# A change to a kernel

A Trainium2 kernel in raw Bass. Each change is traced through the code before it is run; then its result is given, and at the end why.

## The inputs

From the reference program:

~~~python
D_MODEL = 1024
BATCH = 1
SEQ = 256
DEPTH = 2
N_MIXERS = 3
BLOCK = 128
RMS_EPS = 1e-6
SWA_HEADS = 16
SWA_KV_HEADS = 2
SWA_HEAD_DIM = 64
SWA_WINDOW = 128
REL_BUCKETS = 32
REL_MAX_DIST = 128
SB_HEADS = 16
SB_HEAD_DIM = 64
MLA_HEADS = 16
MLA_NOPE_DIM = 64
MLA_ROPE_DIM = 32
MLA_V_DIM = 64
MLA_Q_RANK = 384
MLA_KV_RANK = 256
ROPE_THETA = 10000.0
FFN_DIM = 2816
N_EXPERTS = 8
TOP_K = 2
EXPERT_DIM = 3584
kernel_name = 'hybrid_swa_stickbreak_mla_moe_trunk'
_drawn_inputs = setup_inputs
def setup_inputs(seed: int = 0) -> dict:
    key = jax.random.key(seed)
    ks = jax.random.split(key, 24)
    f32 = jnp.float32
    nA, nB, nC = _n_layers_of(0), _n_layers_of(1), _n_layers_of(2)
    n_dense, n_moe = len(range(0, DEPTH, 2)), len(range(1, DEPTH, 2))
    def w(k, shape, fan_in):
        return jax.random.normal(k, shape, f32) * (fan_in ** -0.5)
    def gain(k, shape):
        return 1.0 + 0.02 * jax.random.normal(k, shape, f32)
    qkv_a = (SWA_HEADS + 2 * SWA_KV_HEADS) * SWA_HEAD_DIM
    mla_down = MLA_Q_RANK + MLA_KV_RANK + MLA_ROPE_DIM
    return {
        'x': jax.random.normal(ks[0], (BATCH, SEQ, D_MODEL), f32),
        'rel_bias': 0.5 * jax.random.normal(ks[1], (REL_BUCKETS, SWA_HEADS), f32),
        'attn_norm': gain(ks[2], (DEPTH, D_MODEL)),
        'ffn_norm': gain(ks[3], (DEPTH, D_MODEL)),
        'final_norm': gain(ks[4], (D_MODEL,)),
        'swa_w_qkv': w(ks[5], (nA, D_MODEL, qkv_a), D_MODEL),
        'swa_b_qkv': 0.02 * jax.random.normal(ks[6], (nA, qkv_a), f32),
        'swa_sinks': 0.5 * jax.random.normal(ks[7], (nA, SWA_HEADS), f32),
        'swa_w_o': w(ks[8], (nA, SWA_HEADS * SWA_HEAD_DIM, D_MODEL), SWA_HEADS * SWA_HEAD_DIM),
        'sb_w_qkv': w(ks[9], (nB, D_MODEL, 3 * SB_HEADS * SB_HEAD_DIM), D_MODEL),
        'sb_w_o': w(ks[10], (nB, SB_HEADS * SB_HEAD_DIM, D_MODEL), SB_HEADS * SB_HEAD_DIM),
        'mla_w_down': w(ks[11], (nC, D_MODEL, mla_down), D_MODEL),
        'mla_q_norm': gain(ks[12], (nC, MLA_Q_RANK)),
        'mla_w_uq': w(ks[13], (nC, MLA_Q_RANK, MLA_HEADS * (MLA_NOPE_DIM + MLA_ROPE_DIM)), MLA_Q_RANK),
        'mla_kv_norm': gain(ks[14], (nC, MLA_KV_RANK)),
        'mla_w_ukv': w(ks[15], (nC, MLA_KV_RANK, MLA_HEADS * (MLA_NOPE_DIM + MLA_V_DIM)), MLA_KV_RANK),
        'mla_w_o': w(ks[16], (nC, MLA_HEADS * MLA_V_DIM, D_MODEL), MLA_HEADS * MLA_V_DIM),
        'ffn_w_gate': w(ks[17], (n_dense, D_MODEL, FFN_DIM), D_MODEL),
        'ffn_w_up': w(ks[18], (n_dense, D_MODEL, FFN_DIM), D_MODEL),
        'ffn_w_down': w(ks[19], (n_dense, FFN_DIM, D_MODEL), FFN_DIM),
        'moe_router': w(ks[20], (n_moe, D_MODEL, N_EXPERTS), D_MODEL),
        'moe_w_gate': w(ks[21], (n_moe, N_EXPERTS, D_MODEL, EXPERT_DIM), D_MODEL),
        'moe_w_up': w(ks[22], (n_moe, N_EXPERTS, D_MODEL, EXPERT_DIM), D_MODEL),
        'moe_w_down': w(ks[23], (n_moe, N_EXPERTS, EXPERT_DIM, D_MODEL), EXPERT_DIM),
    }
def setup_inputs(seed=0):
    import zlib
    import numpy as np
    out = dict(_drawn_inputs(seed))
    spreads = {}
    factors = {'final_norm': 2.872, 'swa_sinks': 5.349}
    for name, (base, spread) in spreads.items():
        noise = np.random.default_rng([zlib.crc32(name.encode()), seed]).standard_normal(out[name].shape)
        drawn = base * np.exp(spread * noise) if base else spread * noise
        out[name] = __import__('jax').numpy.asarray(drawn.astype(out[name].dtype))
    for name, factor in factors.items():
        out[name] = (out[name] * factor).astype(out[name].dtype)
    return out
~~~

## The kernel

This version passes the check below. Parts that the changes do not touch are left out, as marked.

~~~python
from contextlib import ExitStack
import numpy as np
import concourse.bass as bass
from concourse import mybir
F32 = mybir.dt.float32
F32R = mybir.dt.float32r
I32 = mybir.dt.int32
U32 = mybir.dt.uint32
ALU = mybir.AluOpType
ACT = mybir.ActivationFunctionType
AX = mybir.AxisListType
P = 128
SEQ, D = 256, 1024
TB = SEQ // P
DT = D // P
HALF = 512
DH = D // HALF
# ... lines 18 to 21 left out
GROUP = 4
# ... lines 23 to 25 left out
E, EDIM = 8, 3584
BT = HALF // P
QUAD = 32
GROUPS = P // QUAD
CHUNKS = 3
CAP = CHUNKS * QUAD
SPAN = EDIM // GROUPS
# ... lines 33 to 35 left out
SPAN_TILES = SPAN // P
OUT = D // GROUPS
SLOTS = 8
SLOT = EDIM
LOADS = 2 * DT + 2 * GROUPS
LANDED = (16, 32, 48)
LIGHT = (1, 7)
LIGHT_CHUNKS = 2
LIGHT_CAP = LIGHT_CHUNKS * QUAD
HEAVY_BEFORE = E - len(LIGHT)
RANKS = [LIGHT.index(n) + HEAVY_BEFORE if n in LIGHT else n - sum(m < n for m in LIGHT) for n in range(E)]
PASSES = 1 + -(-(SEQ - LIGHT_CAP) // LIGHT_CAP)
assert LIGHT[-1] == E - 1
def chunks(i):
    return CHUNKS if isinstance(i, int) and i % E not in LIGHT else LIGHT_CHUNKS
def ahead_of(i, heavy, light):
    if isinstance(i, int):
        return sum(light if e in LIGHT else heavy for e in range(i))
# ... lines 54 to 61 stand in the diff
SOFT_TOP = 30.0
LATE = 3
NORMS = [("attn_norm", 0), ("ffn_norm", 0), ("attn_norm", 1), ("ffn_norm", 1), ("final_norm", None)]
NORM_ORDER = [(tb, dh) for dh in range(DH) for tb in range(TB)]
HALF_T = DT // 2
# ... lines 67 to 114 left out
C_IDENT, C_TRI, C_BEFORE, C_FLIP, C_IOTA = 0, P, 2 * P, 3 * P, 4 * P
C_DESC = C_IOTA + SEQ
C_TOKEN = C_DESC + E
C_SLOT = C_TOKEN + 3 * TB
# ... lines 119 to 132 left out
    for tb in range(TB):
# ... lines 134 to 155 left out
        self.at, self.fills, self.frees, self.next = {}, [0] * 8, [0] * 8, 0
    def use(self, key, bank=None, counted=True):
        if bank is None:
            bank = self.next
            self.next = (bank + 1) % 8
        self.at[key] = (bank, self.fills[bank], self.frees[bank])
        self.fills[bank] += 1
        self.frees[bank] += counted
LAST = H // GROUP - 1
def plan():
# ... lines 166 to 194 left out
    for tb, bank in enumerate((4, 5)):
        u.use(("wo0", 0, tb), bank)
    u.use(("oT0", 1), 6)
    for tb, bank in enumerate((2, 7)):
# ... lines 199 to 217 left out
    for tb in range(TB):
# ... lines 219 to 234 left out
        for tb in range(TB):
# ... lines 236 to 239 left out
        for tb in range(TB):
            u.use(("wo1", dh, tb), (4, 5, 0, 1)[2 * dh + tb])
    transposed("xT", (2, 3, 6, 7))
    u.use("quad logits", 4)
    u.use("logits", 5)
    u.use("places", 0)
    u.use(("first gather", 0), 1)
    u.use(("first gather", 1), 5)
    u.use("first slots", 7)
    fills, frees = list(u.fills), list(u.frees)
    for kind in ("g", "u"):
        for b in range(2 * CHUNKS):
# ... lines 252 to 257 stand in the diff
    frees = [b - a for a, b in zip(frees, u.frees)]
    return u.at, fills, frees
USES, FILLS, FREES = plan()
SKIPPED = [(kind, b) for kind in ("g", "u") for b in range(2 * LIGHT_CHUNKS, 2 * CHUNKS)] + [("y", 1)]
# ... lines 262 to 268 stand in the diff
    def __init__(self, engine, sem):
        self.engine, self.sem, self.n, self.i, self.each = engine, sem, 0, None, 0
    def mark(self, instruction):
        instruction.then_inc(self.sem, 1)
# ... lines 273 to 275 left out
    def loop(self, i, first, each):
        self.i, self.each = i, each
        self.n -= first * each
# ... lines 279 to 283 left out
def build(nc, a):
    ctx = ExitStack()
    with ctx:
        def sb(name, shape, dt=F32):
            return ctx.enter_context(nc.sbuf_tensor(name, shape, dt))
        def sem(name):
            return ctx.enter_context(nc.semaphore(name))
# ... lines 291 to 332 left out
        item_expert = sb("item_expert", [P, E], I32)
        pcol = sb("pcol", [P, TB, 1])
        top = sb("top", [P, TB, E])
        top_at = sb("top_at", [P, TB, E], U32)
        token = sb("token", [P, TB, 3])
        next_slots = sb("next_slots", [P, 3])
# ... lines 339 to 346 stand in the diff
        split_size = 2 * SPLIT * unit_size
        input_size = 2 * DT * SEQ
        with nc.sbuf_tensor("split_area", [P, split_size + input_size + 6 * HALF], F32R) as split_area:
# ... lines 350 to 367 left out
        before = consts[:, C_BEFORE:C_BEFORE + P]
        flip = consts[:, C_FLIP:C_FLIP + P]
        iota = consts[:, C_IOTA:C_IOTA + SEQ]
# ... lines 371 to 414 left out
        act_up = work[:, 0:CHUNKS * SPAN].rearrange("p (c f) -> p c f", c=CHUNKS)
        w0 = CHUNKS * SPAN
        place = work[:, w0:w0 + TB * CAP].rearrange("p (t s) -> p t s", t=TB)
        w0 += TB * CAP
        x_gained = [work[:, w0 + n * HALF:w0 + (n + 1) * HALF] for n in range(TB)]
        w0 = (SLOTS // 2) * SLOT
        gathered = late_area[:, w0:w0 + DT * CAP].rearrange("p (t s) -> p t s", t=DT)
        w0 = split_size + input_size
        hidden_turned = late_area[:, w0:w0 + CHUNKS * SPAN].rearrange("p (c f) -> p c f", c=CHUNKS)
        y_sb = qT[:, 0:CHUNKS, 0:OUT]
        h_rows = kv_area[:, 0:CHUNKS * OUT].rearrange("p (c n) -> p c n", c=CHUNKS)
        quad_logits = kv_area[:, D:D + SEQ]
        place_back = kv_area[:, D:D + CHUNKS * SEQ].rearrange("p (c s) -> p c s", c=CHUNKS)
        slot_rows = consts[:, C_SLOT:C_SLOT + CHUNKS]
        minus_slot_rows = consts[:, C_SLOT + CHUNKS:C_SLOT + 2 * CHUNKS]
# ... lines 430 to 440 stand in the diff
        hidden_ready = sem("hidden_ready")
        next_rows_ready = sem("next_rows_ready")
        gathered_ready = sem("gathered_ready")
        x_added = sem("x_added")
        place_back_ready = sem("place_back_ready")
# ... lines 446 to 452 left out
        psum_full = [sem(f"psum_full{n}") for n in range(8)]
        psum_free = [sem(f"psum_free{n}") for n in range(8)]
# ... lines 455 to 501 left out
        items_ready = sem("items_ready")
        order_ready = sem("order_ready")
        place_ready = sem("place_ready")
# ... lines 505 to 514 stand in the diff
        stored = sem("stored")
# ... lines 516 to 522 stand in the diff
        def filled(ins, key):
# ... lines 524 to 539 stand in the diff
                full(eng, key)
            else:
                eng.wait_ge(units_used, COUNTED[n])
        def load_used(eng, m, i):
            if m in LOAD_ENDS:
                full(eng, load_end(m, i), i)
            else:
                eng.wait_ge(loads_used, i * LOAD_COUNTED[-1] + LOAD_COUNTED[m])
# ... lines 548 to 558 left out
        def make_high_halves(act, n):
            r, c = n % RAW, narrow.get(n, HALF)
            act.wait_ge(raw_full[r], 16)
            for part, signal in ((0, half_high), (1, high_done)):
                tiles = slice(part * HALF_T // 2, (part + 1) * HALF_T // 2)
                nc.scalar.copy(high[n % SPLIT][:, tiles, 0:c], raw[r][:, tiles, 0:c]).then_inc(signal, 1)
        def make_low_halves(dve, n, halves):
            r, c = n % RAW, narrow.get(n, HALF)
            for part, made, signal in ((0, half_high, half_low), (1, high_done, low_done)):
                dve.wait_ge(made, halves if part == 0 else n + 1)
                tiles = slice(part * HALF_T // 2, (part + 1) * HALF_T // 2)
# ... lines 570 to 576 left out
        def make_low_half(dve, n, part):
# ... lines 578 to 605 left out
        def _(sp):
            for tb in range(TB):
                sp.dma_start(x[:, tb, :], a["x"][0, tb * P:(tb + 1) * P, :]).then_inc(x_loaded[tb], 16)
            def load(n, dst, src):
                if n >= RAW:
                    sp.wait_ge(low_done, n - RAW + 1)
                sp.dma_start(dst, src).then_inc(raw_full[n % RAW], 16)
            def row_half(n, w, k, c0, c1):
                r0 = k * HALF_T * P
# ... lines 615 to 624 left out
            def quarters(n, w, c0):
                for k in range(2):
                    for dh in range(DH):
                        m, r0, lo = n + DH * k + dh, k * HALF_T * P, c0 + dh * HALF
                        load(m, raw[m % RAW][:, :, :],
                             w[r0:r0 + HALF_T * P, lo:lo + HALF].rearrange("(t p) n -> p t n", p=P))
            def rows(n, w, r0, r1):
# ... lines 632 to 637 left out
            sp.dma_start(consts[:, P:C_COLS], a["consts"][:, P:C_COLS]).then_inc(consts_loaded, 16)
            deep_half(AT["q0"] + 2, w, HALF)
            sp.wait_ge(rows_stored, 16)
            sp.dma_start(hankel,
                         bass.AP(bias_dram, 1, [[1, P], [2 * WINDOW, H], [1, WINDOW]])).then_inc(hankel_loaded, 16)
            deep_half(AT["q0"] + 3, w, HALF + SEQ)
            quarters(AT["wo0"], a["swa_w_o"][0], 0)
            for kind, b in block_order(FFN_BLOCKS):
# ... lines 646 to 648 left out
                else:
                    (rows if kind == "down" else columns)(AT[("ffn", kind, b)], a["ffn_w_" + kind][0], lo, hi)
# ... lines 651 to 655 left out
            def slot_clear(m):
                if m < SLOTS // 2:
                    last = -(-(m + 1) * SLOT // unit_size)
                    sp.wait_ge(low_done, N_MOE - RAW + last)
                else:
                    full(sp, ("wo1", 0 if m == SLOTS // 2 else DH - 1, TB - 1))
            def expert_loads(e, i):
                for m in range(LOADS):
                    if m >= SLOTS:
                        load_used(sp, m - SLOTS, 0 if i is None else i)
                    elif i is None:
                        slot_clear(m)
                    else:
                        load_used(sp, m - SLOTS + LOADS, i - 1)
                    slot, arrived = slots[m % SLOTS], load_full[m % SLOTS]
                    if m < 2 * DT:
                        kind, t = ("gate", "up")[m // DT], m % DT
                        src = a["moe_w_" + kind][0][bass.ds(e, 1), t * P:(t + 1) * P, :].rearrange("o d f -> (o d) f")
                        sp.dma_start(slot, src).then_inc(arrived, 16)
                        continue
                    w = a["moe_w_down"][0][bass.ds(e, 1), :, :].rearrange("o (p r) d -> (o p) (r d)", p=P)
                    c0 = (m - 2 * DT) * SLOT
                    sp.dma_start(slot, w[:, c0:c0 + SLOT]).then_inc(arrived, 16)
            def expert_of(n):
                return sp.value_load(item_expert[0:1, n], min_val=0, max_val=E - 1)
            expert_loads(0, None)
            sp.wait_ge(order_ready, 1)
            for n in range(1, E):
                expert_loads(expert_of(slice(n, n + 1)), n)
            sp.wait_ge(items_ready, 1)
            items = sp.value_load(n_items[0:1, 0:1], min_val=E, max_val=PASSES * E)
            with sp.If(items > E):
# ... lines 688 to 696 stand in the diff
                        sp.wait_ge(half_scaled, 1)
                    else:
                        sp.wait_ge(h_ready, TB * GROUPS * (len(NORMS) - 1 - LATE) + DH * tb + dh + 1)
                    cols = slice(dh * HALF, (dh + 1) * HALF)
                    sp.dma_start(a["out"][0, tb * P:(tb + 1) * P, cols], h[:, tb, cols]).then_inc(stored, 16)
            sp.wait_ge(stored, 16 * TB * DH)
        @block.gpsimd
        def _(pool):
# ... lines 705 to 707 left out
            nc.gpsimd.affine_select(out=ident, in_=ones[:, :], compare_op=ALU.is_equal, fill=0.0, base=0, pattern=[[-1, P]],
                                    channel_multiplier=1).then_inc(ident_set, 1)
            nc.gpsimd.memset(minus_ones, -1.0).then_inc(ones_set, 1)
            taken(pool, "bias rows")
# ... lines 712 to 727 left out
            taken(pool, "columns")
# ... lines 729 to 733 left out
            nc.gpsimd.tensor_tensor(router[:, :, 0:E], router[:, :, 0:E],
                                    gains[3].unsqueeze(2).to_broadcast([P, DT, E]), ALU.mult).then_inc(router_ready, 1)
            for n in range(FT):
                pool.wait_ge(fail_ready, n + 1)
                if n >= 2:
                    for half in range(2):
                        full(pool, ("z", n - 2, half))
                nc.gpsimd.tensor_copy(fail_high[n % 2], soft[n % 2]).then_inc(fail_high_ready, 1)
# ... lines 742 to 749 stand in the diff
                for c in range(CHUNKS):
# ... lines 751 to 774 stand in the diff
            def load_gain(k):
                name, layer = NORMS[k]
                row = a[name].rearrange("(o d) -> o d", o=1) if layer is None else a[name][layer:layer + 1]
                if k > LATE:
                    act.wait_ge(h_ready, TB * GROUPS * (k - LATE))
# ... lines 780 to 784 left out
            def added(name):
                return lambda tb, dh: taken(act, (name, dh, tb))
# ... lines 787 to 809 left out
            def late_norm(k, name, unit, next_table, between=None):
                added = lambda tb, dh: taken(act, (name, dh, tb))
# ... lines 812 to 947 left out
            def sticks(c):
                for half in range(2):
                    p = full(act, ("z", c, half))
                    freed(nc.scalar.activation(stick[c][:, half, :], p[:, 0:3 * P], ACT.Exp), ("z", c, half))
# ... lines 952 to 978 left out
            def routed_part(j):
                b = full(act, ("xT", j))
                freed(nc.scalar.copy(routed[:, 2 * j:2 * j + 2, :].rearrange("p t s -> p (t s)"), b), ("xT", j))
# ... lines 982 to 985 left out
            nc.scalar.activation(picks[:, 5, :], picks[:, 4, :], ACT.Exp).then_inc(gap_exp, 1)
            nc.scalar.preload_act_table(ACT.Silu)
            def item(i):
# ... lines 989 to 995 stand in the diff
                    p = full(act, ("y", 1), i)
                    freed(nc.scalar.copy(y_sb[:, 2, :], p[:, 0:OUT]), ("y", 1))
            b = full(act, ("first gather", 0))
            freed(nc.scalar.copy(gathered[:, 0:4, :], b[:, 0:4 * CAP].rearrange("p (t s) -> p t s", t=4)), ("first gather", 0))
            for n in range(E - 1):
                item(n)
            act.wait_ge(items_ready, 1)
            items = act.value_load(n_items[0:1, 0:1], min_val=E, max_val=PASSES * E)
            with act.Fori(E - 1, items) as i:
                item(i)
# ... lines 1006 to 1016 left out
        def _(dve):
# ... lines 1018 to 1024 left out
            def add_to_x(key, tb, dh, i=None, scale=None):
                b = full(dve, key, i)
                part = x[:, tb, dh * HALF:(dh + 1) * HALF]
                if scale is None:
                    ins = V.tensor_tensor(part, part, b, ALU.add)
                else:
                    ins = V.scalar_tensor_tensor(part, b, scale, part, ALU.mult, ALU.add)
                freed(ins, key)
# ... lines 1033 to 1036 left out
            def norm(k, name=None, unit=None):
# ... lines 1038 to 1047 left out
                def scaled(tb, quarters=range(GROUPS)):
                    for q in quarters:
                        rows, gain = [v.rearrange("p (t q f) -> p q t f", q=GROUPS, f=QUAD)[:, q, :, :]
                                      for v in (x[:, tb, :], gain_row[:, :])]
                        V.scalar_tensor_tensor(h[:, tb, q * OUT:(q + 1) * OUT].rearrange("p (t f) -> p t f", f=QUAD), rows,
                                               rstd[:, k, tb:tb + 1], gain, ALU.mult, ALU.mult).then_inc(h_ready, 1)
# ... lines 1054 to 1077 left out
            def input_part_low(name, j):
                inputs[0] += 1
                dve.wait_ge(input_high_ready, inputs[0])
                part = slice(2 * j, 2 * j + 2)
# ... lines 1082 to 1092 left out
            def row_scales(k, unit=None):
# ... lines 1094 to 1100 left out
                V.tensor_tensor(diagonal, ident.unsqueeze(1).to_broadcast([P, TB, P]),
                                rstd[:, k, :].unsqueeze(2).to_broadcast([P, TB, P]), ALU.mult).then_inc(diagonal_ready, 1)
# ... lines 1103 to 1153 left out
            V.tensor_scalar(minus_sinks[:, :].rearrange("p (g f j) -> p g f j", g=H // GROUP, f=2),
                            sinks[:, :].rearrange("p (g j f) -> p g f j", g=H // GROUP, f=2),
                            -1.0, None, ALU.mult).then_inc(minus_sinks_ready, 1)
            spread_scales(0)
            b = full(dve, "columns")
            V.tensor_scalar(first_biases[:, :], b[:, 0:2], SCALE, None, ALU.mult).then_inc(first_biases_ready, 1)
# ... lines 1160 to 1170 left out
            def biased(g):
# ... lines 1172 to 1174 left out
                for kind, c0, c1 in (("s1", 0, 2 * P), ("s0", 2 * P, 3 * P)):
                    for half in range(2):
                        first = GROUP * g + half
# ... lines 1178 to 1205 left out
            V.tensor_tensor(qT[:, 0:2, :], b.rearrange("p (t s) -> p t s", t=2), by_token(spread),
                            ALU.mult).then_inc(first_queries_ready, 1)
# ... lines 1208 to 1248 left out
            for kind, b in block_order(FFN_BLOCKS):
                if whole_depth(("ffn", kind, b)):
                    for c in range(2):
                        cols = slice(c * HALF, (c + 1) * HALF)
                        n = AT[("ffn", kind, b)] + c
                        if kind == "gate":
                            halves_added(("fg", b, c), n, f_gate[:, cols])
                            gate = f_gate[:, cols].rearrange("p (t s) -> p t s", t=2)
                            V.tensor_tensor(gate, gate, by_token(spread), ALU.mult).then_inc(gate_scaled, 1)
                        else:
# ... lines 1259 to 1262 left out
                            V.tensor_tensor(f_prod[:, cols], f_silu[:, cols], f_up[:, cols], ALU.mult).then_inc(prod_ready, 1)
# ... lines 1264 to 1285 left out
                elif kind == "down" and b < FFN_BLOCKS - 2:
                    ffn_low(b + 1)
                    if b == 1:
                        V.tensor_scalar(mask_scale[:, :], ident, -MASKED, None, ALU.mult).then_inc(masks_ready, 1)
# ... lines 1290 to 1293 left out
            for j in range(FT // 2):
                if j >= 2:
                    sums = head_sums[j % 2]
                    halves_added(("q1", j), AT["q1"] + j, sums)
                    V.scalar_tensor_tensor(qT[:, 2 * j:2 * j + 2, :], sums.rearrange("p (t s) -> p t s", t=2), SCALE,
                                           by_token(spread), ALU.mult, ALU.mult).then_inc(heads_ready, 1)
# ... lines 1300 to 1306 left out
            def keys_scaled(j):
                V.tensor_tensor(kT[:, 2 * j:2 * j + 2, :], head_sums[j % 2].rearrange("p (t s) -> p t s", t=2),
                                by_token(spread), ALU.mult).then_inc(heads_ready, 1)
# ... lines 1310 to 1360 left out
            def link(ins):
                steps.mark(ins)
                steps.settle()
# ... lines 1364 to 1375 left out
            freed(V.tensor_tensor(logits, b[:, 0:TB * E].rearrange("p (t e) -> p t e", t=TB), wide(rstd[:, 3, :]), ALU.mult),
                  "logits")
            taken(dve, "logits")
            for tb in range(TB):
                ins = V.max(top[:, tb, :], logits[:, tb, :])
            link(ins)
            for tb in range(TB):
                ins = V.max_index(top_at[:, tb, :], top[:, tb, :], logits[:, tb, :])
            link(ins)
            link(V.tensor_copy(R[2], top_at[:, :, :]))
            V.tensor_tensor(K[4], top[:, :, 1], top[:, :, 0], ALU.subtract).then_inc(gap_ready, 1)
            expert = iota[:, 0:E].unsqueeze(1).to_broadcast([P, TB, E])
            for n, chosen in ((0, R[1]), (1, R[4])):
                ins = V.tensor_tensor(chosen, expert, R[2][:, :, n:n + 1].to_broadcast([P, TB, E]), ALU.is_equal)
            link(ins)
# ... lines 1391 to 1393 left out
            link(V.scalar_tensor_tensor(first_posm, b[:, 0:TB * E].rearrange("p (t e) -> p t e", t=TB), 1.0, R[6],
                                        ALU.add, ALU.mult))
            for tb in range(TB):
                ins = V.tensor_scalar(place[:, tb, :], iota[:, 1:CAP + 1], first_posm[:, tb, 0:1], None, ALU.is_equal)
            ins.then_inc(place_ready, 1)
            last_scaled[2]()
            def at_pass(n):
                return slice(n % E, n % E + 1) if isinstance(n, int) else bass.ds(n & (E - 1), 1)
            def choose(e):
                steps.mark(V.tensor_copy(pcol[:, :, :], posm[:, :, e]))
                steps.settle()
                for tb in range(TB):
                    ins = V.tensor_scalar(place[:, tb, :], iota[:, 1:CAP + 1], pcol[:, tb, :], None, ALU.is_equal)
# ... lines 1407 to 1411 left out
            def slots_spread():
                steps.settle()
                for j in range(GROUPS):
# ... lines 1415 to 1430 stand in the diff
                choose_weights(at_pass(i + 1))
                p = full(dve, "next", i)
                freed(V.tensor_copy(next_slots[0:CAP, :], p[0:CAP, 0:3]), "next")
                taken(dve, "next", i)
                slots_spread()
                for c in range(CHUNKS):
                    V.scalar_tensor_tensor(next_row[c][:, :], next_sum[:, c, 0:1], float(GROUPS), quarter[:, c:c + 1],
                                           ALU.mult, ALU.add).then_inc(next_rows_ready, 1)
                for b in range(2 * chunks(i)):
                    p = full(dve, ("u", b), i)
                    taken(dve, ("g", b), i)
                    weight = slot_sum[:, b // 2, 1:2]
                    hidden_part = by_rows_of_down(swiglu_part(b))
                    freed(V.scalar_tensor_tensor(hidden_part, from_bank(p), weight, hidden_part, ALU.mult, ALU.mult), ("u", b))
                    taken(dve, ("u", b), i)
                    V.transpose(hidden_turned[:, b // 2, b % 2 * PART:(b % 2 + 1) * PART],
                                swiglu_part(b)).then_inc(hidden_ready, 1)
                dve.wait_ge(rows_gathered, i * (16 * CHUNKS) + 16 * CHUNKS)
# ... lines 1449 to 1461 stand in the diff
                V.tensor_tensor(part, part, bank[:, first:first + 2, 0:OUT], ALU.add).then_inc(x_added, 1)
            def items_ordered():
                link(V.scalar_tensor_tensor(order_key[:, :], by_expert[:, 2 * TB, :], float(E), tie, ALU.mult, ALU.subtract))
                link(V.tensor_tensor(item_at[:, :, :], order_key[:, :].unsqueeze(1).to_broadcast([P, E, E]),
                                     order_key[:, :].unsqueeze(2).to_broadcast([P, E, E]), ALU.is_gt))
                link(V.tensor_reduce(order_rank[:, :], item_at[:, :, :], axis=AX.X, op=ALU.add))
                link(V.tensor_tensor(item_at[:, :, :], order_rank[:, :].unsqueeze(1).to_broadcast([P, E, E]),
                                     rank_row.unsqueeze(2).to_broadcast([P, E, E]), ALU.is_equal))
                rows = [P, 2 * TB + 2, E, E]
                link(V.tensor_tensor(item_parts[:, :, :, :], by_expert[:, :, :].unsqueeze(2).to_broadcast(rows),
                                     item_at[:, :, :].unsqueeze(1).to_broadcast(rows), ALU.mult))
                link(V.tensor_reduce(by_item[:, :, :], item_parts[:, :, :, :], axis=AX.X, op=ALU.add))
                V.tensor_copy(item_expert[:, :], item_experts).then_inc(order_ready, 1)
                link(V.tensor_tensor(order_key[:, :], item_counts, cap_row, ALU.subtract))
                link(V.tensor_reduce(crowd[:, 0:1], order_key[:, :], axis=AX.X, op=ALU.max))
                for n in range(1, PASSES):
                    V.tensor_scalar(crowd[:, n:n + 1], crowd[:, 0:1], float((n - 1) * LIGHT_CAP), float(E), ALU.is_gt, ALU.mult)
                link(V.memset(crowd[:, PASSES:PASSES + 1], float(E)))
                link(V.tensor_reduce(crowd[:, PASSES + 1:PASSES + 2], crowd[:, 1:PASSES + 1], axis=AX.X, op=ALU.add))
                V.tensor_copy(n_items[:, :], crowd[:, PASSES + 1:PASSES + 2]).then_inc(items_ready, 1)
            V.tensor_copy(by_expert[:, 2 * TB + 1, :], iota[:, 0:E])
            freed(V.tensor_copy(by_expert[:, 2 * TB, :], b[:, TB * E:(TB + 1) * E]), "places")
            taken(dve, "places")
            dve.wait_ge(gap_exp, 1)
            link(V.tensor_scalar(K[6], K[5], 1.0, None, ALU.add))
            link(V.reciprocal(K[7], K[6]))
            link(V.tensor_tensor(K[8], K[5], K[7], ALU.mult))
            link(V.tensor_tensor(R[7], R[1], wide(K[7]), ALU.mult))
            link(V.tensor_tensor(R[8], R[4], wide(K[8]), ALU.mult))
            link(V.tensor_tensor(first_comb, R[7], R[8], ALU.add))
            weights_of(first_comb[:, :, 0:1])
            b = full(dve, ("first gather", 1))
            freed(V.tensor_copy(gathered[:, 4:8, :], b[:, 0:4 * CAP].rearrange("p (t s) -> p t s", t=4)), ("first gather", 1))
            b = full(dve, "first slots")
            freed(V.tensor_copy(next_slots[0:CAP, :], b[0:CAP, 0:3]), "first slots")
            taken(dve, "first slots")
            slots_spread()
# ... lines 1499 to 1505 stand in the diff
                steps.loop(i, E - 1, 7)
# ... lines 1507 to 1513 stand in the diff
                V.tensor_tensor(total_sq[:, tb:tb + 1], sumsq[:, tb, 0:1], sumsq[:, tb, 1:2],
                                ALU.add).then_inc(total_sq_ready, 1)
            def root_inverse(tb):
                dve.wait_ge(root_ready, TB * k + tb + 1)
                V.reciprocal(rstd[:, k, tb:tb + 1], root[:, tb:tb + 1]).then_inc(rstd_ready, 1)
            def half_scaled_here(tb, dh):
                cols = slice(dh * HALF, (dh + 1) * HALF)
                V.scalar_tensor_tensor(h[:, tb, cols], x[:, tb, cols], rstd[:, k, tb:tb + 1], gain_row[:, cols],
                                       ALU.mult, ALU.mult).then_inc(h_ready, 1)
# ... lines 1523 to 1536 left out
            V.tensor_tensor(x_gained[1], x[:, 1, HALF:D], gain_row[:, HALF:D], ALU.mult).then_inc(half_gained, 1)
# ... lines 1538 to 1541 left out
        def _(pe):
            def mm(out, lhsT, rhs, start, stop, **kw):
                return nc.tensor.matmul(out, lhsT, rhs, start=start, stop=stop, **kw)
# ... lines 1545 to 1594 left out
            def tokens(tb):
                return slice(tb * P, (tb + 1) * P)
# ... lines 1597 to 1689 left out
            def keys_and_values_flipped():
# ... lines 1691 to 1693 left out
                for tb in range(TB):
                    ins = mm(b[:, tb * P:(tb + 1) * P], kv_rows[:, tb, 0:KV * HD], flip, tb == 0, tb == TB - 1,
                             skip_group_check=True)
# ... lines 1697 to 1796 left out
            def ffn_down(b):
                n0 = AT[("ffn", "down", b)]
                pe.wait_ge(f_low_ready, b + 1)
                for k in range(end(("ffn", "down", b)) - n0 + 1):
# ... lines 1801 to 1806 left out
                    for tb, s, dh in steps:
                        key = ("fy", dh, tb)
                        first = b == 0 and k == 0 and s == 0
# ... lines 1810 to 1834 left out
            def sb_scores(n):
# ... lines 1836 to 1844 left out
                for half in range(2):
                    diagonal = z[half].rearrange("p (k s) -> p k s", k=TB)[:, :, 0:P]
                    ins = mm(diagonal, mask_scale[:, :], mask_tri[:, :].unsqueeze(1).to_broadcast([P, TB, P]), False, False,
                             skip_group_check=True)
# ... lines 1849 to 1865 left out
            def sb_sums(n):
                pe.wait_ge(fail_high_ready, n + 1)
                pe.wait_ge(fail_low_ready, n + 1)
                for half in range(2):
                    b = bank[:, USES[("z", n, half)][0], :]
                    parts = (fail_high[n % 2][:, half, :], fail_low[n % 2][:, half, :])
# ... lines 1872 to 1933 left out
            for t in range(DT):
# ... lines 1935 to 1937 left out
                ins = mm(b[j * QUAD:(j + 1) * QUAD, 0:SEQ], router[:, t, :], routed[:, t, :], t < 4, t >= 4,
                         skip_group_check=True)
# ... lines 1940 to 1942 left out
            for tb in range(TB):
                ins = mm(b[:, tb * E:(tb + 1) * E], quad_logits[:, tokens(tb)], fold, tb == 0, tb == TB - 1,
                         skip_group_check=True)
# ... lines 1946 to 1953 left out
            def quad(j):
                return slice(j * QUAD, (j + 1) * QUAD)
            def first_gather():
                outs = [begin(pe, ("first gather", part)) for part in range(2)]
                for tb in range(TB):
                    pe.wait_ge(h_ready, GROUPS * (tb + 1))
                    for part in range(2):
                        for n in range(HALF_T):
                            for q in range(GROUPS):
                                c0 = q * OUT + (part * HALF_T + n) * QUAD
                                ins = mm(outs[part][quad(q), n * CAP:(n + 1) * CAP], h[:, tb, c0:c0 + QUAD], place[:, tb, :],
                                         tb == 0 and n == 0, tb == TB - 1, skip_group_check=True)
                        if tb == TB - 1:
                            filled(ins, ("first gather", part))
            def slot_sums(key, i=None):
                b = begin(pe, key, i)
                for tb in range(TB):
                    for c in range(CHUNKS):
                        ins = mm(b[quad(c), 0:3], place[:, tb, quad(c)], token[:, tb, :], tb == 0, tb == TB - 1,
                                 skip_group_check=True)
                filled(ins, key)
# ... lines 1975 to 1980 left out
            def gate_or_up(kind, m0, i):
                def part(b, t, w):
                    key = (kind, b)
                    out = begin(pe, key, i) if t == 0 else bank[:, USES[key][0], :]
                    w = w.rearrange("p (j f r) -> p j f r", j=GROUPS, f=QUAD)
                    for j in range(GROUPS):
                        ins = mm(out[quad(j), 0:PART].rearrange("p (f r) -> p f r", f=QUAD), gathered[:, t, quad(b // 2)],
                                 w[:, j, :, b % 2 * TURNS:(b % 2 + 1) * TURNS], t == 0, t == DT - 1,
                                 skip_group_check=True)
                    if t == DT - 1:
                        filled(ins, key)
                    return ins
                joint, parts = DT if kind == "g" else DT - 2, 2 * chunks(i)
                for t in range(joint):
                    w = load(m0 + t, i)
                    for b in range(parts):
                        ins = part(b, t, w)
                    load_done(ins, m0 + t)
                last = [(t, load(m0 + t, i)) for t in range(joint, DT)]
                for b in range(parts):
                    for t, w in last:
# ... lines 2002 to 2008 stand in the diff
                    order = [(s, c) for s in range(SPAN_TILES) for c in range(chunks(i))]
                    if j == GROUPS - 1:
                        order.sort(key=lambda sc: (min(sc[0], SPAN_TILES // 2 + 1), sc[1] * (sc[0] > SPAN_TILES // 2)))
                    for s, c in order:
                        if s == SPAN_TILES // 2 and w[1] is None:
                            w[1] = load(m + 1, i)
                        n = j * SPAN_TILES + s
                        if n % (BLOCKS // 2) == 0:
                            pe.wait_ge(hidden_ready, ahead_of(i, 2 * CHUNKS, 2 * LIGHT_CHUNKS) + (2 * c + n // (BLOCKS // 2) + 1))
                        first, final = (j, s) == (0, 0), (j, s) == (GROUPS - 1, SPAN_TILES - 1)
                        key = ("y", c // 2)
                        out = begin(pe, key, i) if first and c != 1 else bank[:, USES[key][0], :]
                        cols = slice(c % 2 * OUT, (c % 2 + 1) * OUT)
                        for q in range(GROUPS):
                            part, c0 = divmod(s * D + q * OUT, SLOT)
                            ins = mm(out[quad(q), cols], hidden_turned[:, c, n * QUAD:(n + 1) * QUAD], w[part][:, c0:c0 + OUT],
                                     first and c != 1, final, skip_group_check=True)
                        if final and c > 0:
                            filled(ins, key)
# ... lines 2028 to 2033 stand in the diff
                else:
                    pe.wait_ge(gathered_ready, i * CHUNKS)
                gate_or_up("g", 0, i)
                pe.wait_ge(place_ready, i + 2)
# ... lines 2038 to 2048 stand in the diff
                    for c in range(LIGHT_CHUNKS):
                        for q in range(GROUPS):
                            ins = mm(bank[:, tb * GROUPS + q, 0:OUT], place_back[quad(q), c, tokens(tb)],
                                     y_sb[quad(q), c, :], c == 0, c == LIGHT_CHUNKS - 1, skip_group_check=True)
                    ins.then_inc(scattered, 1)
            keep_clock(("first gather", 1), 1)
# ... lines 2055 to 2057 left out
            slot_sums("first slots")
            for n in range(E - 1):
                item(n, n == 0)
            pe.wait_ge(items_ready, 1)
            items = pe.value_load(n_items[0:1, 0:1], min_val=E, max_val=PASSES * E)
            with pe.Fori(E - 1, items) as i:
                item(i)
            last_scattered(items - 1)
# ... lines 2066 to 2068 left out
def kernel(**inputs):
# ... lines 2070 to 2075 left out
    a = {name: nc.dram_tensor(f"in_{name}", v.shape, F32, kind="ExternalInput").ap() for name, v in arrays.items()}
    a["out"] = nc.dram_tensor("result", (1, SEQ, D), F32, kind="ExternalOutput").ap()
    build(nc, a)
    result = run_bass_kernel_spmd(nc, [{f"in_{name}": v for name, v in arrays.items()}], core_ids=[0])
    return result.results[0]["result"]
~~~

## The check

Each version is built for the chip and then run in the instruction-level simulator with its race detector on. The run must end, and the outputs must be finite and agree with the reference within bounds. A version can fail by a data race, a semaphore race, a deadlock, NaN or inf, wrong values, a read of memory that it has not written, or a refusal by the build. The simulator fills memory that was never written with NaN and refuses most reads of bytes that still belong to an earlier tile. The race detector takes semaphore waits and drains, with what follows from them, as order. Queue order serves between TensorE's matmuls and transposes, except in the row-tile case below; on another engine it does not order a compute instruction's write after an earlier compute instruction's read, whatever the distance. It also counts as data races, when nothing orders them, two engines on one PSUM bank and 32-partition quadrant, reads included; two matmuls from different row tiles of one tiling mode into one bank and quadrant; and two Pool instructions in which different Q7 cores both read or both write the same 16 partitions, the cores being counted from each operand's start partition. A wait on an engine's compute instruction covers its earlier compute instructions. Most reads of SBUF or PSUM bytes last written under another tensor's name are refused, padding included.

## Change 1, to the kernel above

~~~diff
--- before.py
+++ after.py
@@ -54,8 +54,6 @@
     return i * light + HEAVY_BEFORE * (heavy - light)
 QKV_TILES = (H + 2 * KV) * HD // P
 OTHERS = QKV_TILES + 2 * DT
-SUMS = 16 * CHUNKS
-SUM_STARTS = 16 * (TB + 1)
 EPS = 1e-6
 SCALE = HD ** -0.5
 MASKED = -1e30
@@ -252,6 +250,8 @@
             u.use((kind, b), b)
         if kind == "g":
             u.use("next", 7)
+    for q in range(GROUPS):
+        u.use(("back", q), q)
     for n in range(2):
         u.use(("y", n), 6 + n)
     fills = [b - a for a, b in zip(fills, u.fills)]
@@ -262,7 +262,9 @@
 SKIPS = [sum(USES[key][0] == b for key in SKIPPED) for b in range(8)]
 LIGHT_FILLS = [n - less for n, less in zip(FILLS, SKIPS)]
 LIGHT_FREES = [n - less for n, less in zip(FREES, SKIPS)]
-IN_LOOP = {"g", "u", "y", "next"}
+def none_back(b, i):
+    return int(b < GROUPS and not (isinstance(i, int) and i == 0))
+IN_LOOP = {"g", "u", "y", "next", "back"}
 def looped(key):
     return (key if isinstance(key, str) else key[0]) in IN_LOOP
 class Steps:
@@ -339,8 +341,6 @@
         next_sum = sb("next_sum", [P, CHUNKS, 3])
         slot_sum = sb("slot_sum", [P, CHUNKS, 3])
         quarter = sb("quarter", [P, CHUNKS])
-        slot_spare = sb("slot_spare", [P, CHUNKS])
-        slot_row = [sb(f"slot_row{c}", [P, 1], I32) for c in range(CHUNKS)]
         slot_token = sb("slot_token", [P, CHUNKS])
         next_row = [sb(f"next_row{c}", [P, 1], I32) for c in range(CHUNKS)]
         n_items = sb("n_items", [P, 1], I32)
@@ -430,11 +430,8 @@
         bank = ctx.enter_context(nc.psum_tensor("bank", [P, 8, HALF], F32))
         bias_dram = nc.dram_tensor("bias_dram", [H, 2 * WINDOW], F32)
         h_dram = nc.dram_tensor("h_dram", [SEQ * GROUPS, OUT], F32)
-        sum_dram = nc.dram_tensor("sum_dram", [(SEQ + CAP) * GROUPS, OUT], F32)
         def whole_rows(dram, r0, r1):
             return dram[r0 * GROUPS:r1 * GROUPS, :].rearrange("(r q) n -> r (q n)", q=GROUPS)
-        def sum_rows(r0, r1):
-            return whole_rows(sum_dram, r0, r1)
         load_full = [sem(f"load_full{n}") for n in range(SLOTS)]
         loads_used = sem("loads_used")
         scattered = sem("scattered")
@@ -505,10 +502,7 @@
         h_stored = sem("h_stored")
         weights_ready = sem("weights_ready")
         rows_gathered = sem("rows_gathered")
-        slots_ready = sem("slots_ready")
         pool_steps = sem("pool_steps")
-        summed = sem("summed")
-        x_back = sem("x_back")
         act_steps = sem("act_steps")
         dve_steps = sem("dve_steps")
         eps_set = sem("eps_set")
@@ -516,7 +510,7 @@
         def begin(pe, key, i=None):
             b, _, n = USES[key]
             if looped(key):
-                pe.wait_ge(psum_free[b], ahead_of(i, FREES[b], LIGHT_FREES[b]) + n)
+                pe.wait_ge(psum_free[b], ahead_of(i, FREES[b], LIGHT_FREES[b]) + (n - none_back(b, i)))
             elif n > 0:
                 pe.wait_ge(psum_free[b], n)
             return bank[:, b, :]
@@ -524,16 +518,13 @@
             ins.then_inc(psum_full[USES[key][0]], 1)
         def full(eng, key, i=None):
             b, n, _ = USES[key]
-            eng.wait_ge(psum_full[b], ahead_of(i, FILLS[b], LIGHT_FILLS[b]) + (n + 1) if looped(key) else n + 1)
+            eng.wait_ge(psum_full[b], ahead_of(i, FILLS[b], LIGHT_FILLS[b]) + (n + 1 - none_back(b, i)) if looped(key) else n + 1)
             return bank[:, b, :]
         def freed(ins, key):
             ins.then_inc(psum_free[USES[key][0]], 1)
         def taken(eng, key, i=None):
             b, _, n = USES[key]
-            eng.wait_ge(psum_free[b], ahead_of(i, FREES[b], LIGHT_FREES[b]) + (n + 1) if looped(key) else n + 1)
-        def results_copied(eng, i):
-            b, _, n = USES["next"]
-            eng.wait_ge(psum_free[b], ahead_of(i + 1, FREES[b], LIGHT_FREES[b]) + n)
+            eng.wait_ge(psum_free[b], ahead_of(i, FREES[b], LIGHT_FREES[b]) + (n + 1 - none_back(b, i)) if looped(key) else n + 1)
         def used(eng, n):
             key = ENDS[n]
             if key is not None:
@@ -688,9 +679,6 @@
                 with sp.Fori(E, items, E) as before_pass:
                     with sp.Fori(0, E) as n:
                         expert_loads(expert_of(bass.ds(n, 1)), before_pass + n)
-            sp.wait_ge(summed, (items - 1) * SUMS + SUM_STARTS)
-            for tb in range(TB):
-                sp.dma_start(x[:, tb, :], sum_rows(tb * P, (tb + 1) * P)).then_inc(x_back, 16)
             for tb in range(TB):
                 for dh in range(DH):
                     if (tb, dh) == (1, 1):
@@ -742,8 +730,6 @@
             for tb in range(TB):
                 pool.wait_ge(h_ready, (tb + 1) * GROUPS)
                 pool.dma_start(whole_rows(h_dram, tb * P, (tb + 1) * P), h[:, tb, :]).then_inc(h_stored, 16)
-                pool.dma_start(sum_rows(tb * P, (tb + 1) * P), x[:, tb, :]).then_inc(summed, 16)
-            pool.dma_start(sum_rows(SEQ, SEQ + CAP), x[0:CAP, 0, :]).then_inc(summed, 16)
             pool.wait_ge(h_stored, 16 * TB)
             def rows_for_next(i):
                 pool.wait_ge(next_rows_ready, i * CHUNKS + CHUNKS)
@@ -751,24 +737,11 @@
                     pool.sem_inc(pool_steps, 1)
                     pool.indirect_dma_start(out=h_rows[:, c, :], out_offset=None, in_=h_dram[:, :],
                                             in_offset=bass.IndirectOffsetOnAxis(next_row[c][:, 0:1], 0)).then_inc(rows_gathered, 16)
-            def results_added(i):
-                pool.wait_ge(slots_ready, i * CHUNKS + CHUNKS)
-                pool.wait_ge(summed, i * SUMS + SUM_STARTS)
-                taken(pool, ("y", 0), i)
-                results_copied(pool, i)
-                for c in range(CHUNKS):
-                    pool.sem_inc(pool_steps, 1)
-                    pool.indirect_dma_start(out=sum_dram[:, :],
-                                            out_offset=bass.IndirectOffsetOnAxis(slot_row[c][:, 0:1], 0),
-                                            in_=y_sb[:, c, :], in_offset=None, compute_op=ALU.add).then_inc(summed, 16)
             for n in range(E - 1):
                 rows_for_next(n)
-                if n < E - 2:
-                    results_added(n)
             pool.wait_ge(items_ready, 1)
             items = pool.value_load(n_items[0:1, 0:1], min_val=E, max_val=PASSES * E)
             with pool.Fori(E - 1, items) as i:
-                results_added(i - 1)
                 rows_for_next(i)
         @block.scalar
         def _(act):
@@ -989,7 +962,6 @@
                 for b in range(2 * chunks(i)):
                     p = full(act, ("g", b), i)
                     freed(nc.scalar.activation(by_rows_of_down(swiglu_part(b)), from_bank(p), ACT.Silu), ("g", b))
-                act.wait_ge(summed, i * SUMS + SUM_STARTS)
                 p = full(act, ("y", 0), i)
                 freed(nc.scalar.copy(y_sb[:, 0:2, :], p.rearrange("p (c n) -> p c n", c=2)), ("y", 0))
                 if chunks(i) == CHUNKS:
@@ -1415,16 +1387,23 @@
                     for c in range(CHUNKS):
                         ins = V.tensor_copy(next_sum[j * QUAD:(j + 1) * QUAD, c, :], next_slots[c * QUAD:(c + 1) * QUAD, :])
                 link(ins)
-            def item(i):
-                dve.wait_ge(summed, i * SUMS + SUM_STARTS)
+            def rows_placed(parts):
+                link(V.tensor_scalar(slot_token[:, :], slot_sum[:, :, 2], -float(SEQ), float(SEQ), ALU.mult, ALU.add))
+                link(V.tensor_tensor(slot_token[:, :], slot_token[:, :], slot_sum[:, :, 0], ALU.add))
+                for c in parts:
+                    ins = V.tensor_scalar(place_back[:, c, :], iota, slot_token[:, c:c + 1], None, ALU.is_equal)
+                ins.then_inc(place_back_ready, 1)
+            def results_added(i):
+                for q in range(GROUPS):
+                    p = full(dve, ("back", q), i).rearrange("p (t n) -> p t n", t=TB)
+                    part = x[:, :, q * OUT:(q + 1) * OUT]
+                    freed(V.tensor_tensor(part, part, p, ALU.add), ("back", q))
+            def item(i, first=False):
+                if not first:
+                    rows_placed(range(chunks(i - 1) if isinstance(i, int) else CHUNKS))
                 link(V.tensor_copy(slot_sum[:, :, :], next_sum[:, :, :]))
-                link(V.tensor_tensor(slot_spare[:, :], slot_sum[:, :, 2], minus_slot_rows, ALU.mult))
-                link(V.scalar_tensor_tensor(slot_spare[:, :], slot_sum[:, :, 0], float(GROUPS), slot_spare[:, :],
-                                            ALU.mult, ALU.add))
-                link(V.tensor_tensor(slot_spare[:, :], slot_spare[:, :], slot_rows, ALU.add))
-                for c in range(CHUNKS):
-                    rows = slot_spare if c < chunks(i) else slot_rows
-                    V.tensor_copy(slot_row[c][:, :], rows[:, c:c + 1]).then_inc(slots_ready, 1)
+                if chunks(i) < CHUNKS:
+                    link(V.memset(slot_sum[:, chunks(i):CHUNKS, 2:3], 0.0))
                 here = posm[:, :, at_pass(i)]
                 steps.mark(V.tensor_scalar(here, here, -float(chunks(i) * QUAD), None, ALU.add))
                 choose(at_pass(i + 1))
@@ -1449,13 +1428,8 @@
                 for c in range(CHUNKS):
                     V.transpose(gathered[:, :, c * QUAD:(c + 1) * QUAD],
                                 h_rows[:, c, :].rearrange("p (t f) -> p t f", t=DT)).then_inc(gathered_ready, 1)
-            def last_rows_added():
-                link(V.tensor_scalar(slot_token[:, :], slot_sum[:, :, 2], -float(SEQ), float(SEQ), ALU.mult, ALU.add))
-                link(V.tensor_tensor(slot_token[:, :], slot_token[:, :], slot_sum[:, :, 0], ALU.add))
-                for c in range(LIGHT_CHUNKS):
-                    ins = V.tensor_scalar(place_back[:, c, :], iota, slot_token[:, c:c + 1], None, ALU.is_equal)
-                ins.then_inc(place_back_ready, 1)
-                dve.wait_ge(x_back, 16 * TB)
+                if not first:
+                    results_added(i)
             def row_added(tb, dh):
                 first = tb * GROUPS + 2 * dh
                 part = x[:, tb, dh * HALF:(dh + 1) * HALF].rearrange("p (q n) -> p q n", q=2)
@@ -1499,7 +1473,7 @@
             link(V.tensor_tensor(quarter[:, :], slot_rows, minus_slot_rows, ALU.add))
             items_ordered()
             for n in range(E - 1):
-                item(n)
+                item(n, n == 0)
             dve.wait_ge(items_ready, 1)
             items = dve.value_load(n_items[0:1, 0:1], min_val=E, max_val=PASSES * E)
             with dve.Fori(E - 1, items) as i:
@@ -1507,7 +1481,7 @@
                 item(i)
                 steps.end()
             steps.after(items - 1)
-            last_rows_added()
+            rows_placed(range(LIGHT_CHUNKS))
             k = len(NORMS) - 1
             def sums_added(tb):
                 dve.wait_ge(sumsq_ready, len(NORM_ORDER) * k + DH * (tb + 1))
@@ -2002,7 +1976,21 @@
                         ins = part(b, t, w)
                         if b == parts - 1:
                             load_done(ins, m0 + t)
-            def expert_down(i):
+            def results_back(i):
+                pe.wait_ge(place_back_ready, i)
+                taken(pe, ("y", 0), i - 1)
+                if not isinstance(i, int) or chunks(i - 1) == CHUNKS:
+                    taken(pe, ("y", 1), i - 1 if isinstance(i, int) else E - 2)
+                parts = chunks(i - 1) if isinstance(i, int) else CHUNKS
+                outs = [begin(pe, ("back", q), i) for q in range(GROUPS)]
+                for tb in range(TB):
+                    for c in range(parts):
+                        for q in range(GROUPS):
+                            ins = mm(outs[q][:, tb * OUT:(tb + 1) * OUT], place_back[quad(q), c, tokens(tb)],
+                                     y_sb[quad(q), c, :], (tb, c) == (0, 0), c == parts - 1, skip_group_check=True)
+                            if (tb, c) == (TB - 1, parts - 1):
+                                filled(ins, ("back", q))
+            def expert_down(i, first):
                 for j in range(GROUPS):
                     m = 2 * DT + 2 * j
                     w = [load(m, i), None]
@@ -2028,6 +2016,8 @@
                         if s == SPAN_TILES // 2 and c == chunks(i) - 1:
                             load_done(ins, m)
                     load_done(ins, m + 1)
+                    if j == 1 and not first:
+                        results_back(i)
             def item(i, first=False):
                 if first:
                     taken(pe, ("first gather", 0))
@@ -2038,11 +2028,13 @@
                 pe.wait_ge(weights_ready, i + 2)
                 slot_sums("next", i)
                 gate_or_up("u", DT, i)
-                expert_down(i)
+                expert_down(i, first)
             def last_scattered(i):
-                pe.wait_ge(place_back_ready, 1)
+                pe.wait_ge(place_back_ready, i + 1)
                 for b in range(2 * CHUNKS):
                     taken(pe, ("u", b), i if b < 2 * LIGHT_CHUNKS else E - 2)
+                for q in range(GROUPS):
+                    taken(pe, ("back", q), i)
                 taken(pe, ("y", 0), i)
                 taken(pe, "next", i)
                 for tb in range(TB):
~~~

### Trace

1. Hunks in order.
- Constants: `SUMS`, `SUM_STARTS` go.
- Plan: `("back", q)` added on banks 0 to 3, after g, next, u.
- `none_back` and `IN_LOOP`: new count correction.
- SBUF: `slot_spare`, `slot_row` go.
- DRAM: `sum_dram` goes. Semaphores: `slots_ready`, `summed`, `x_back` go.
- `begin`, `full`, `taken`: subtract `none_back`; `results_copied` goes.
- SP: reload of `x` goes.
- Pool: stores to `sum_dram` and accumulating scatters go.
- ACT: wait on `summed` before the `y_sb` copy goes.
- DVE: `rows_placed` writes `slot_token`, `place_back`; `results_added` adds banks 0 to 3 into `x`; a memset of `slot_sum` is added.
- PE: `results_back` inside `expert_down` after j == 1; `last_scattered` waits are changed.

2. Bank counts. Banks 0 to 3 now have `FREES` = `FILLS` = 3 per item (g, u, back), and none is in `SKIPPED`. Item 0 emits no back. With base B, item 0's g needs B, its u needs B+1. Item 1's g needs B+3-1 = B+2, which is item 0's g and u. Its back begins at B+3+2-1 = B+4, after its own u is freed. Item 2's g needs B+6-1 = B+5, which is 2+3. For runtime i the light and heavy totals are both 3, so `ahead_of` gives 3i and the -1 holds. For i = 0, `none_back` is 0; for banks 4 to 7 it is 0. The same arithmetic serves `full`: back of item 1 waits for fill B'+3+3-1 = B'+5, the fifth. Counts agree.

3. Does `taken(pe, ("y", 0), i - 1)` break at runtime i = 7, where `ahead_of(6)` uses the loop formula? Item 6's true history is 5 heavy and 1 light, while the formula gives 6 heavy. Bank 6 carries only y0 in either kind of item, so the totals are equal. Bank 7 would differ, and there the code passes the integer: `i - 1 if isinstance(i, int) else E - 2`, item 6, which is heavy. For i = 2 the preceding item 1 is light, so the y1 wait is skipped. That closes it.

4. Step count in the loop. `steps.loop(i, E - 1, 7)`. Old body: four links, the mark on `here`, one in `choose`, one in `slots_spread` = 7, so `choose_weights` adds none. New body: two links in `rows_placed`, copy, memset (`chunks` of a runtime value is 2), `here`, `choose`, `slots_spread` = 7. Same count. Static items are counted as they are traced.

5. `place_back_ready`. DVE item 1 raises it to 1, item i to i, and the final `rows_placed` to `items`. PE waits for i in `results_back(i)` and i + 1 with i = items-1 at the end. Can DVE overwrite `place_back` while PE reads it? DVE item i-1 ends in `full(dve, ("back", q), i-1)` for all four q. Each fill is on that q's last matmul, so all reads are over. The first write, in item 1, covers kv_area columns 1024 to 1791, including `quad_logits` at 1024 to 1279. PE read those for "logits" and DVE waited for that fill before the router work. `h_rows` is columns 0 to 767, disjoint.

6. `y_sb`. ACT overwrites it in item i after `full(act, ("y", 0), i)`. That fill comes in j == 3, after `results_back(i)` in PE's program order; the Trainium skill states that matmuls start and complete in program order, so the wait covers the reads. PE reads item i-1's copy after y0, and y1 when heavy, were freed. The deleted `summed` wait protected Pool's DMA reads, which are gone too.

7. Matmuls of `results_back`. Per q: lhsT `place_back[quad(q), c, tokens(tb)]` is K=32, M=128; rhs `y_sb[quad(q), c, :]` is N=256 on the same partitions. Row tile q writes only bank q, so two row tiles never share a bank. Columns are tb*256 to tb*256+255, within 512. Start is true only at (0, 0). It clears the bits of the whole bank on the quadrants written, which are all four. The first tb = 1 matmul therefore finds clear bits and overwrites, as the Trainium skill's PSUM page describes for groups sharing a bank. tb = 0 is already complete. The open y groups are in banks 6 and 7, untouched.

8. Values. `slot_token` = token for a filled slot, 256 + token for an empty one (flag 0), so `iota` 0 to 255 picks nothing for empty slots. `next_sum[j quad, c]` repeats chunk c's slots on every quadrant, matching y's layout of quadrant q holding output columns q*256 onward. The add uses `x[:, :, q*OUT:(q+1)*OUT]`, the same order as `row_added`. At i = 7 three chunks of heavy item 6 are returned. At i >= 8 the preceding item is light, but `parts` is still 3. Chunk 2's flag was zeroed by the memset, so its `place_back` columns are 0. `y_sb` chunk 2 then holds item 6's written finite data, so the product is 0 and no NaN arises. Light item 1 is followed by `parts` = 2 at i = 2.

9. DVE hazards on its own queue. `slot_token` is rewritten in item i+1 after the earlier `place_back` reads; the linked copy of `slot_sum` after them was settled, covering them. The `slot_sum` copy in item i overwrites weights read in item i-1; the two links of `rows_placed` lie between. In item 0 there is no earlier reader. The memset comes after the linked copy and is itself linked; it touches column 2 only, while the weights use column 1. `x` is read and written by `results_added(i)` and again in item i+1: links lie between. The final `row_added` follows `rows_placed(range(LIGHT_CHUNKS))`, whose settled links replace the removed `x_back` wait. The old readers of `x` at item 1 are DVE's own in the fourth norm, with links between, that norm's ACT squares, already awaited for `rstd`, and PE transposes, behind "logits". That closes `x` as far as the lines are printed.

10. Removed DVE wait on `summed` at item start: did it also guard `next_row` or `h_rows`? `next_row` is rewritten only after `rows_gathered` reached 48(i) in the preceding item. `h_rows` is refilled only after `next_rows_ready`, raised after the preceding transposes through intervening links. `h` stays protected for the final norm: Pool waited on `h_stored` before any gather, and DVE waits on `rows_gathered`. Three increments per item remain on `rows_gathered`.

11. A cycle? PE's `results_back(i)` needs DVE's start of item i, and u freed. DVE raises both before `results_added(i)`, which waits only for PE after j == 1. PE item i+1 needs `gathered_ready`, raised before `results_added(i)`. DVE item i+1 starts after banks 0 to 3 are full, and PE needs nothing of it before then. SP's loads depend on PE being done with earlier slots, and after item 0 on DVE's `order_ready` and `items_ready`, both raised before DVE's item 0. No cycle is found.

12. The end. `last_scattered` takes u, all four backs at items-1, y0 and next. Banks 4 and 5 use item 6 as before. Bank 7's y1 free of item 6 is behind the later "next" count. DVE's full reads of banks 0 to 3 are over, so no bank conflict arises.

13. PSUM reads on DVE in `results_added`: one tensor input from PSUM and one from SBUF, shapes [128, 2, 256] each, legal. The removed buffers leave more room. `Steps.end` and `load_end` are left out; counts of 7 and unchanged load order give nothing against them.

14. No fault was found. The riskiest access is PE's write of banks 0 to 3 in mid-item with counts missing one in item 0; `(n - none_back(b, i))` closes it, and the memset closes the stale third chunk. The forecast is a pass, with remaining risk in the unseen helper lines.

Verdict before the run: it passes the check (chance of passing: 87 in 100).

### Result

The version deadlocked.

~~~text
DeadlockException: Deadlock detected!
simulate(): machine quiescent with 18 timeline(s) still parked — deadlock:
  core 0 I-12221: parked on SemWait { wait: SyncWait { sync_type: semaphore, id: 108, ant_name: Some("loads_used"), wait_mode: sem_ge_imm, wait_value: Some(19), wait_reg: None }, receive_overhead_ns: 0 }
  core 0 I-1337: parked on SemWait { wait: SyncWait { sync_type: semaphore, id: 111, ant_name: Some("next_rows_ready"), wait_mode: sem_ge_imm, wait_value: Some(6), wait_reg: None }, receive_overhead_ns: 8 }
  core 0 I-1948: parked on SemWait { wait: SyncWait { sync_type: semaphore, id: 134, ant_name: Some("psum_full6"), wait_mode: sem_ge_imm, wait_value: Some(15), wait_reg: None }, receive_overhead_ns: 8 }
[cut]
~~~

## Trying a fix

SP is parked on `loads_used` 19, Pool on `next_rows_ready` 6 (raised in DVE's item 1, for item 2's rows), and likely ACT on `psum_full6` 15, bank 6 being y0's. So PE sits in item 0, likely just after load 19, where j == 1 ends. The change passes `first` to `expert_down`, but the loop there reassigns it: `first, final = (j, s) == (0, 0), ...`. At the end of j == 1 it is False even in item 0, and `results_back(0)` runs. Its `taken(pe, ("y", 0), -1)` adds `ahead_of(-1)`, an empty sum, so PE waits for item 0's own y0 release. ACT gives that only after the fill in j == 3, which PE never reaches. The repair must keep the item's flag apart from the matmul's start flag; renaming the parameter does so. DVE's printed `item` does not rebind its `first`.

~~~diff
--- before.py
+++ after.py
@@ -1991,5 +1991,5 @@
                             if (tb, c) == (TB - 1, parts - 1):
                                 filled(ins, ("back", q))
-            def expert_down(i, first):
+            def expert_down(i, opening):
                 for j in range(GROUPS):
                     m = 2 * DT + 2 * j
@@ -2017,5 +2017,5 @@
                             load_done(ins, m)
                     load_done(ins, m + 1)
-                    if j == 1 and not first:
+                    if j == 1 and not opening:
                         results_back(i)
             def item(i, first=False):
~~~

Item 0 now issues no `results_back`, which is what `none_back` and DVE's `results_added` assume; every later item issues one. PE can then reach j == 3 and fill y0. No count or space changes. The first real returns, in item 1 and in the runtime loop, have not been run yet, so a race on `x`, `place_back` or `y_sb` could still show, but the printed waits cover them. A pass is expected. Chance of passing: 85 in 100.

The patched version passed the check.

The pass confirms that the rebound name was the fault. It does not confirm the two readings marked likely, which rest on left-out lines and on messages that name no engine. The patch cures it: item 0 no longer emits `results_back`, and the wait is not loosened. It adds no order and gives up no part of the change; the printed code shows no other place to mend. The patched version was not run on a chip.

## Why change 1 failed

The rule is Python's scoping, from the code: a parameter is an ordinary local name, and a tuple assignment in the body rebinds it for every later test. A wait emitted in one engine's stream ahead of the work that leads to its own count can never be met. Before the change `expert_down` took no such flag, so its local `first` served only the matmuls, and no wait for y0's release stood between j == 1 and j == 3. A chip would hang too: the hang page of the Trainium skill names unsatisfiable waits as a cause.

The trace in hindsight. Step 2 went wrong: "Item 0 emits no back." It took `if j == 1 and not first` to test the argument, and never followed `first` through the body of `expert_down`. The assignment `first, final = ...` is printed between the signature and that test. Running j = 0 and j = 1 of item 0 by hand would have shown `results_back(0)` emitted.

Step 3 tried `taken(pe, ("y", 0), i - 1)` only for i = 7, and the y1 wait beside it for i = 7 and i = 2. Step 11, "No cycle is found", is false: it rests on step 2 and never ran item 0, and its list of what `results_back(i)` needs leaves out y0's release, the wait that hung. Step 14 names the missing back of item 0 as the riskiest place and closes it with the counts, not with the guard that should omit it. With the guard mended in the patched version, those counts passed the check.

Step 10's "Three increments per item remain on `rows_gathered`" means three DMAs of 16 each, 48 in all.

To carry over. When a change adds a parameter to a Python builder function and tests it late in the body, search the body for assignments to that name, tuple targets included. Run the first item through the guard before trusting counts that assume it skips.
